# Two-layer transformer block: four token mixers and a gated feed-forward network

A Trainium2 kernel in Tile, and a series of changes to it. Each change is traced through the code, then its result is given.

Each of the `DEPTH` layers runs `mixing`, which computes a gated recurrence, a state-space scan and two attention branches, and then a feed-forward part over the 22 hidden blocks of `HID`. Matrix operands are kept as an F32R high part and a low part, and `mm3` sums three TensorE matmuls per 128-row chunk into one PSUM bank. The last layer forms most of its up projection in `up2`, where `seven` uses seven products of sub-blocks and `t_sums` prepares the sums of the activations. VectorE, ScalarE and GpSimd split operands and do the elementwise work, and the first two empty PSUM, while DMAs load weights through the rotating slots of the pool `wt`. Accesses to tiles are tracked, so the scheduler orders each reader behind its writer and each new tile of a tag behind the release of the tile whose slot it takes.

## The inputs

The reference program's inputs, by name, type and shape:

~~~text
x: float32 [1, 512, 1024]
c: float32 [1, 1024]
ctx: float32 [1, 256, 1024]
c_ctx: float32 [1024]
ada_w: float32 [2, 1024, 6144]
ada_b: float32 [2, 6144]
w_in: float32 [2, 1024, 7688]
hgrn_lb: float32 [2, 2, 256]
hgrn_norm: float32 [2, 256]
ssd_conv_w: float32 [2, 5, 768]
ssd_conv_b: float32 [2, 768]
ssd_dt_bias: float32 [2, 2, 4]
ssd_a_log: float32 [2, 2, 4]
ssd_d: float32 [2, 4]
ssd_norm: float32 [2, 256]
na_rpb: float32 [2, 4, 15, 31]
q_norm: float32 [2, 64]
k_norm: float32 [2, 64]
w_branch: float32 [2, 4, 256, 1024]
w_out: float32 [2, 1024, 1024]
ln1_g: float32 [2, 1024]
ln1_b: float32 [2, 1024]
ffn_w_up: float32 [2, 1024, 5632]
ffn_w_down: float32 [2, 2816, 1024]
ln2_g: float32 [2, 1024]
ln2_b: float32 [2, 1024]
~~~

## The kernel

This version passes the check below. Parts that the changes do not touch are left out, as marked.

~~~python
import math
from contextlib import ExitStack
import numpy as np
import concourse.bass as bass
import concourse.tile as tile
from concourse import mybir
from concourse._compat import with_exitstack
from concourse.masks import make_identity
F32 = mybir.dt.float32
F32R = mybir.dt.float32r
U8 = mybir.dt.uint8
I32 = mybir.dt.int32
AF = mybir.ActivationFunctionType
ALU = mybir.AluOpType
AX = mybir.AxisListType
PSUM = bass.MemoryType.PSUM
DRAM = bass.MemoryType.DRAM
P = 128
D = 1024
KT = D // P
NL = 512
NC_ = 256
NT = NL + NC_
TI = NT // P
DEPTH = 2
NP = (4, 2, 3)
FILL0 = (9, 3, 1, 0, 1, 1)
FILL1 = (12, 2, 1, 0, 1, 1)
GRID_W = 64
HID = 2816
IN_COLS = 7688
ALPHA = (2.0 * DEPTH) ** 0.25
EPS = 1e-6
NEG = -1.0e30
O_AQ, O_AFF, O_AFB, O_AV, O_AG = 0, 256, 512, 768, 1024
O_BZ, O_BX, O_DT = 1280, 1536, 2304
O_CQ, O_CK, O_CV = 2312, 2568, 2824
O_DQ, O_DK, O_GATE = 3080, 3336, 3592
_c2 = -(0.5 ** (1 / 3))
_c1 = (-_c2 / 2) ** (1 / 3)
RS = (-((_c1 / 2) ** (1 / 3)), _c1, _c2)
RS_GUESS = float(1597463007 + math.log2(-RS[0]) * 2 ** 23 - 2 ** 31)
LEVELS = (64, 32, 16, 8, 4, 2, 1)
# ... lines 44 to 73 left out
def block_kernel(ctx, tc, t, out, dbg=None):
# ... lines 75 to 77 left out
    def mark(label):
        cur[0] = label
        dbg.get("mark", lambda label: None)(label)
    kp = ctx.enter_context(tc.tile_pool(name="kp", bufs=1))
    wt = ctx.enter_context(tc.tile_pool(name="wt", bufs=1))
    sm = ctx.enter_context(tc.tile_pool(name="sm", bufs=2))
    ps = ctx.enter_context(tc.tile_pool(name="ps", bufs=1, space=PSUM))
    dr = ctx.enter_context(tc.tile_pool(name="dr", bufs=1, space=DRAM))
    uid = [0]
    def nm(s):
        uid[0] += 1
        return f"{s}_{uid[0]}"
    def pm():
        return ps.tile([P, 512], F32, tag="pm", name=nm("pm"), bufs=2)
    def pl():
        return ps.tile([P, 512], F32, tag="pl", name=nm("pl"), bufs=2)
    def pq():
        return ps.tile([P, 512], F32, tag="pq", name=nm("pq"), bufs=3)
    pw_n = [0]
    def pw():
        pw_n[0] += 1
        return pl() if pw_n[0] % 2 else pq()
    def pacc():
        return ps.tile([P, 512], F32, tag="po", name=nm("po"), bufs=1)
    mm = nc.tensor.matmul
    ident = kp.tile([P, P], F32, name="ident")
    make_identity(nc, ident)
    masks = kp.tile([P, 6, 64], U8, name="masks")
    tri = kp.tile([P, 6, P], F32, name="tri")
    rope = kp.tile([P, NL // P, 2, 2, 16], F32, name="rope")
    colmask = kp.tile([P, 3, 32], F32, name="colmask")
    U, LGT, LGE, ULT, ONES, OBLK = (tri[:, n, :] for n in range(6))
    eps = kp.tile([P, 1], F32, name="eps")
    nc.vector.memset(eps, EPS)
    eps4 = kp.tile([P, 1], F32, name="eps4")
    nc.vector.memset(eps4, 4.0 * EPS)
    mhalf = kp.tile([P, 1], F32, name="mhalf")
    nc.vector.memset(mhalf, -0.5)
    NV = 60 + 12 + 4 + 4 + 8
    vec = kp.tile([P, NV], F32, name="vec")
# ... lines 118 to 132 left out
    def convw(l, j, c):
        n = (l * 5 + j) * 6 + c
        return vec[:, n:n + 1]
    def convb(l, c):
        return vec[:, 60 + l * 6 + c:61 + l * 6 + c]
    def hnorm(l, c):
        return vec[:, 72 + l * 2 + c:73 + l * 2 + c]
    def snorm(l, c):
        return vec[:, 76 + l * 2 + c:77 + l * 2 + c]
    lbc = kp.tile([P, 3, 4], F32, name="lbc")
    def lower_bounds():
        e = sm.tile([P, 2, 2, 2], F32, tag="lb1", name=nm("lb1"))
        m = sm.tile([P, 2, 2], F32, tag="lb2", name=nm("lb2"))
# ... lines 146 to 150 left out
        s = sm.tile([P, 2, 2], F32, tag="lb3", name=nm("lb3"))
        nc.vector.tensor_tensor(s, e[:, :, 0, :], e[:, :, 1, :], op=ALU.add)
        nc.vector.reciprocal(s, s)
        f = sm.tile([P, 2, 2], F32, tag="lb4", name=nm("lb4"))
# ... lines 155 to 159 left out
    tiny = kp.tile([P, 1], F32, name="tiny")
    nc.vector.memset(tiny, 1e-18)
    WN = 1056
    def wload(src, a, b):
        wf = wt.tile([P, WN], F32, tag="wf", name=nm("wf"), bufs=2)
        wh = wt.tile([P, WN], F32R, tag="wh", name=nm("wh"), bufs=4)
        wl = wt.tile([P, WN], F32R, tag="wl", name=nm("wl"), bufs=4)
        n = 0
        for s in (src if isinstance(src, list) else [src]):
            k = s.shape[-1]
            nc.sync.dma_start(wf[:, :a * b].rearrange("p (a b) -> p a b", a=a)[:, :, n:n + k], s)
            n += k
        assert n == b
        nc.gpsimd.tensor_scalar(wh[:, :a * b], wf[:, :a * b], 1.0, 0.0, op0=ALU.mult, op1=ALU.add)
        nc.vector.tensor_tensor(wl[:, :a * b], wf[:, :a * b], wh[:, :a * b].bitcast(F32), op=ALU.subtract)
        return (wh[:, :a * b].rearrange("p (a b) -> p a b", a=a),
                wl[:, :a * b].rearrange("p (a b) -> p a b", a=a))
    def wchunk(w, cols, r0=0, nk=8):
        b = sum(n for _, n in cols)
        res = []
        for k0 in range(0, nk, 4):
            a = min(4, nk - k0)
            rows = w[r0 + k0 * P:r0 + (k0 + a) * P, :]
            src = [rows[:, c0:c0 + n].rearrange("(k p) c -> p k c", p=P) for c0, n in cols]
            h_, l_ = wload(src, a, b)
            for k in range(a):
                res.append((h_[:, k, :], l_[:, k, :]))
        pieces(ahead["n"], ahead["lim"])
        return res
    def mm3(po, lhs, rhs):
        n = len(lhs)
        for k in range(n):
            (ah, al), (bh, bl) = lhs[k], rhs[k]
            mm(po, ah, bh, start=(k == 0), stop=False)
            mm(po, ah, bl, start=False, stop=False)
            mm(po, al, bh, start=False, stop=(k == n - 1))
    pair = {"n": 0}
    def split(x):
        if pair["n"] % 2 == 0:
            pair["h"] = wt.tile([P, WN], F32R, tag="wh", name=nm("wh"), bufs=4)
            pair["l"] = wt.tile([P, WN], F32R, tag="wl", name=nm("wl"), bufs=4)
        c = 512 * (pair["n"] % 2)
        pair["n"] += 1
        hi, lo = (pair[q][:, c:c + 512].rearrange("p (k c) -> p k c", k=4) for q in "hl")
        nc.scalar.copy(hi, x)
        nc.vector.tensor_tensor(lo, x, hi.bitcast(F32), op=ALU.subtract)
        return [(hi[:, k], lo[:, k]) for k in range(4)]
    def t_sums(f, B, T):
        V = nc.vector
        for q, x in zip((11, 12, 22, 21), f):
            (nc.gpsimd if q in (11, 21) else V).tensor_tensor(x, B[q][0].bitcast(F32), B[q][1].bitcast(F32), op=ALU.add)
        f11, f12, f22, f21 = f
        def put(n, x):
            nc.scalar.copy(T[n][0], x)
            V.tensor_tensor(T[n][1], x, T[n][0].bitcast(F32), op=ALU.subtract)
        V.tensor_tensor(f11, f12, f11, op=ALU.subtract)
        put(1, f11)
        V.tensor_tensor(f12, f22, f12, op=ALU.subtract)
        V.tensor_tensor(f22, f22, f11, op=ALU.subtract)
        put(2, f22)
        V.tensor_tensor(f21, f22, f21, op=ALU.subtract)
        put(4, f21)
        put(3, f12)
    def seven(raw, F, cp, out_):
        V, G, A = nc.vector, nc.gpsimd, nc.scalar
        n = cp[0].shape[-1]
        a11, a12, a21, a22 = (raw[:, 4 * k:4 * k + 4, m * P:(m + 1) * P] for m in range(2) for k in range(2))
        p1, u2, u3, p5 = cp
        def product(L, name):
            po = pw()[:, :n]
            mm3(po, L, F[name])
            return po
        L1 = split(a11)
        A.copy(p1, product(L1, "11"))
        L22 = split(a22)
        V.tensor_tensor(a22, a21, a22, op=ALU.add)
        A.copy(p5, product(split(a22), "t1"))
        G.tensor_tensor(a21, a11, a21, op=ALU.subtract)
        V.tensor_tensor(a11, a22, a11, op=ALU.subtract)
        V.tensor_tensor(u2, p1, product(split(a11), "t2"), op=ALU.add)
        L3 = split(a21)
        z = product(L22, "t4")
        V.tensor_tensor(u3, u2, product(L3, "t3"), op=ALU.add)
        G.tensor_tensor(u2, u2, p5, op=ALU.add)
        G.tensor_tensor(out_[3], u3, p5, op=ALU.add)
        V.tensor_tensor(out_[2], u3, z, op=ALU.subtract)
        L4 = split(a12)
        V.tensor_tensor(out_[0], p1, product(L4, "21"), op=ALU.add)
        G.tensor_tensor(a12, a12, a11, op=ALU.subtract)
        V.tensor_tensor(out_[1], u2, product(split(a12), "22"), op=ALU.add)
    CG = (0, NC_)
    LG = (NC_, NT)
    class H:
        def __init__(self, tl, nk):
            self.t = tl
            self.nk = nk
        def sl(self, c0, c1, k0=0, nk=None):
            nk = nk or self.nk
            return [(self.t[:, 0, k, c0:c1], self.t[:, 1, k, c0:c1]) for k in range(k0, k0 + nk)]
    def new_h(pool):
        return H(pool.tile([P, 2, KT, NT], F32R, tag="h", name=nm("h"), bufs=1), KT)
    def cm(W, col, h, groups, ps_=None):
        w = [(a[:, col:col + P], b[:, col:col + P]) for a, b in W]
        for g in groups:
# ... lines 264 to 266 left out
    def tm(W, col, n, h, i):
        po = pl()[:, :n]
        mm3(po, h.sl(i * P, (i + 1) * P), [(a[:, col:col + n], b[:, col:col + n]) for a, b in W])
        return po
    cT = kp.tile([P, KT, 16, 2], F32, name="cT")
    modc = {v: kp.tile([P, DEPTH, KT, 2], F32, name=f"modc{v}") for v in (0, 1, 3, 4)}
    garow = kp.tile([P, 256], F32, name="garow")
    def load_c(tp):
        cv = tp.tile([16, P], F32, name="cv")
        nc.sync.dma_start(cv[0:8, :], t["c"].rearrange("o (k p) -> (o k) p", p=P))
        nc.sync.dma_start(cv[8:16, :], t["c_ctx"].rearrange("(k p) -> k p", p=P))
        cs = tp.tile([16, P], F32, name="cs")
# ... lines 279 to 310 left out
    def pieces(n, until=(DEPTH, 0)):
        was = cur[0]
        while n > 0:
            if not ahead["todo"] or ahead["todo"][0] >= until:
                return
            if ahead["gen"] is None:
                ahead["gen"] = ada(*ahead["todo"][0])
            if next(ahead["gen"], 0) == 0:
                ahead["gen"] = None
                ahead["todo"].pop(0)
            else:
                n -= 1
            mark(was)
    def ada_to(l, v):
        pieces(10 ** 6, (l, v))
        if ahead["gen"] is not None:
            l, v = ahead["todo"][0]
            pieces(10 ** 6, (l, v + 1))
    def ada_tiles(w, b):
        ada_to(0, 0)
        ahead.update(w=w, b=b)
    def ada_w():
        return wt.tile([P, WN], F32, tag="wf", name=nm("wa"), bufs=2)[:, :D]
    def shift_scale(l, which):
        b, a = (modc[0], modc[1]) if which == 1 else (modc[3], modc[4])
        return (lambda k, s: a[:, l, k, s:s + 1], lambda k, s: b[:, l, k, s:s + 1])
    def gate_row(pool, l, which, s):
        g = pool.tile([P, D], F32, tag=f"grow{s}", name=nm("grow"), bufs=1)
        row = garow
        for hf in range(2):
            po = pm()
            for j in range(2):
                q = 32 * (2 * hf + j) + s
                mm(po[:, j * 256:(j + 1) * 256], ident[:, q:q + 1].to_broadcast([P, P]), row, start=True, stop=True)
            nc.scalar.copy(g[:, hf * 512:(hf + 1) * 512], po)
        return g
    def rsqrt(z, v, q):
        V = nc.vector
# ... lines 349 to 357 left out
    def rsqrt1(z, v):
        nc.gpsimd.tensor_tensor(z, v, mhalf, op=ALU.pow)
    def ln_stats(src, st=None):
        if st is None:
            st = sm.tile([P, 2, 6], F32, tag="st", name=nm("st"))
            for hf in range(2):
                nc.vector.bn_stats(st[:, hf, :], src[:, hf * 512:(hf + 1) * 512])
        mv = sm.tile([P, 5], F32, tag="mv", name=nm("mv"))
# ... lines 366 to 369 left out
    def ln_apply(dst, src):
        m, rs = ln_stats(src)
        nb = sm.tile([P, 1], F32, tag="nb", name=nm("nb"))
        nc.vector.scalar_tensor_tensor(nb, m, -1.0, rs, op0=ALU.mult, op1=ALU.mult)
        nc.scalar.activation(dst, src, AF.Identity, scale=rs, bias=nb)
    def modulate(tp, h, i, xhs, fs, nd=0):
        s = 1 if i < 2 else 0
        for k2 in range(0, KT, 2):
            hf = tp.tile([P, 2, 2 * P], F32, tag="hf", name=nm("hf"), bufs=2)
# ... lines 379 to 392 left out
    def dump(name, ap):
        if name in dbg:
            nc.sync.dma_start(dbg[name], ap)
    def bcast_dram(ap1, n):
        return ap1.broadcast_to([P, n])
    def mixing(l, h, hpool, W0):
# ... lines 399 to 405 left out
        with tc.tile_pool(name=f"mx{l}", bufs=1, reuse_waits="tile") as mp:
            GB = 1552
            def g6(name, dt=F32):
                return mp.tile([P, GB], dt, tag="g", name=nm(name), bufs=12)
            def s2(shape):
                n = int(np.prod(shape[1:]))
                tl = mp.tile([P, 512], F32, tag="s", name=nm("s"), bufs=11)[:, :n]
                if len(shape) == 2:
                    return tl
                names = ["a", "b", "c", "d"][:len(shape) - 1]
                return tl.rearrange(f"p ({' '.join(names)}) -> p {' '.join(names)}", **dict(zip(names, shape[1:])))
            def small(shape, name, dt=F32, bufs=2):
                return mp.tile(shape, dt, tag=name, name=nm(name), bufs=bufs)
            def tu(tl):
                return tl[:, :1536].rearrange("p (i u s) -> p i u s", i=6, u=2)
            def au(tl):
                return tl[:, :1536].rearrange("p (a s) -> p a s", a=12)
            def tiles_of(tl, g, u):
                return tu(tl)[:, g[0] // P:g[1] // P, u, :]
            def t3(ap):
                return ap.rearrange("p (i s) -> p i s", s=P)
            outs = {}
# ... lines 428 to 432 left out
            def hgrn_cols():
                mark("hgrn_cols")
                q, kf, kb, v = (g6(n) for n in ("aq", "akf", "akb", "av"))
                W = W0[0]
# ... lines 437 to 454 left out
                W = wchunk(w_in, [(O_AFB, 256)])
# ... lines 456 to 459 left out
                W = wchunk(w_in, [(O_AV, 256), (O_DT, 8)])
# ... lines 461 to 465 left out
            def hgrn_gate():
                mark("hgrn_gate")
                sp = dr.tile([2, P, NT], F32, tag=f"asp{l}", name=f"asp{l}")
                W = wchunk(w_in, [(O_AG, 256)])
                for u in range(2):
                    st = mp.tile([P, NT], F32, tag="gs", name=nm("ag"), bufs=2)
# ... lines 472 to 477 left out
            def hgrn(q, kf, kb, v):
# ... lines 479 to 481 left out
                for d, tl in ((0, kf), (1, kb)):
                    gl = g6("agl")[:, :1548].rearrange("p (a s) -> p a s", a=12)
                    B = g6("aB")[:, :1548].rearrange("p (a s) -> p a s", a=12)
# ... lines 485 to 503 left out
                S = []
# ... lines 505 to 541 left out
                for i2 in range(i0, TI, 2):
# ... lines 543 to 545 left out
                    def scores(pr, k_, q_, off=0):
                        for a in range(4):
                            for b in range(2):
                                kb_, qb_ = slice(b * 64, b * 64 + 64), slice((b ^ off) * 64, (b ^ off) * 64 + 64)
                                for hh in range(2):
                                    sl = slice(hh * 64, hh * 64 + 64)
                                    mm(pr[hh][kb_, a * 64:(a + 1) * 64], k_[sl, a, kb_], q_[sl, a, qb_], start=True, stop=True)
                        return [x[:, :256].rearrange("p (a s) -> p a s", a=4) for x in pr]
                    def block(x, b, off=0):
                        return x[b * 64:b * 64 + 64, :, (b ^ off) * 64:(b ^ off) * 64 + 64]
                    for li, hlf in enumerate(LEVELS):
                        E = [s2([P, 4, P]) for _ in range(2)]
                        nb = 64 // hlf
                        def vw(ap):
                            return ap.rearrange("p a (n w s) -> p a n w s", w=2, s=hlf)
# ... lines 561 to 576 left out
                        for hh in range(2):
# ... lines 578 to 580 left out
                            elif li == 1:
                                nc.scalar.copy(D2[:, hh], pr[hh])
                            else:
                                nc.vector.copy_predicated(D2[:, hh], masks[:, li - 2:li - 1, :].to_broadcast([P, 4, 64]), pr[hh])
                    kd = s2([P, 4, P])
                    nc.gpsimd.tensor_tensor(kd, au(kf)[:, a1:a1 + 4], au(kb)[:, a1:a1 + 4], op=ALU.add)
                    pr = scores([pm(), pm()], kd, au(q)[:, a1:a1 + 4])
                    for hh in range(2):
                        nc.vector.copy_predicated(D2[:, hh], masks[:, 5:6, :].to_broadcast([P, 4, 64]), pr[hh])
                        for b in range(2):
                            nc.gpsimd.tensor_copy(block(sc[hh], b), D2[b * 64:b * 64 + 64, hh])
                    qs = []
                    for d, B in ((0, Bf), (1, Bb)):
                        e = s2([P, 4, P])
                        if d == 0:
                            nc.scalar.activation(e, B[:, a1:a1 + 4, 1:129], AF.Exp)
                        else:
                            nc.vector.tensor_tensor(e, B[:, a1:a1 + 4, 128:129].to_broadcast([P, 4, P]), B[:, a1:a1 + 4, 0:128], op=ALU.subtract)
                            nc.scalar.activation(e, e, AF.Exp)
                        nc.gpsimd.tensor_tensor(e, e, au(q)[:, a1:a1 + 4], op=ALU.mult)
# ... lines 601 to 630 left out
                for u in range(2):
                    oo = tu(o)[:, i0:, u, :]
                    nc.vector.scalar_tensor_tensor(oo, oo, hnorm(l, u), t3(sg_[:, u, i0 * P:]), op0=ALU.mult, op1=ALU.mult)
                    split_out(ob, u, oo, i0)
            def split_out(ob, u, src, ia):
                hi, lo = (x[:, u, ia * P:].rearrange("p (i s) -> p i s", s=P) for x in ob)
                nc.gpsimd.tensor_scalar(hi, src, 1.0, 0.0, op0=ALU.mult, op1=ALU.add)
                nc.vector.tensor_tensor(lo, src, hi.bitcast(F32), op=ALU.subtract)
            def ssd_cols():
                mark("ssd_cols")
                res = []
                RW = 776
                for n in range(3):
                    W = wchunk(w_in, [(O_BX + n * 256, 256)])
                    gs_ = qg if n == 2 else both
                    raw = g6("braw")
                    r3 = raw[:, :2 * RW].rearrange("p (u s) -> p u s", u=2)
                    nc.gpsimd.memset(r3[:, :, 0:2], 0.0)
                    nc.gpsimd.memset(r3[:, :, 258:262], 0.0)
                    nc.gpsimd.memset(r3[:, :, 774:776], 0.0)
                    xo = g6("bxc")
                    x3 = xo[:, :1544].rearrange("p (u s) -> p u s", u=2)
                    p0 = 0 if gs_ is both else 260
                    for u in range(2):
                        for po, g in cm(W, u * P, h, gs_, pw):
                            d0 = 2 if g is CG else 262
                            nc.scalar.copy(r3[:, u, d0:d0 + g[1] - g[0]], po)
                        c = n * 2 + u
                        y = x3[:, u, p0:772]
                        nc.scalar.activation(y, r3[:, u, p0:772], AF.Identity, scale=convw(l, 0, c), bias=convb(l, c))
                        for j in range(1, 5):
                            nc.vector.scalar_tensor_tensor(y, r3[:, u, p0 + j:772 + j], convw(l, j, c), y, op0=ALU.mult, op1=ALU.add)
                        nc.scalar.activation(y, y, AF.Silu)
                    res.append(x3)
                return res
            def ssd_gate():
                mark("ssd_gate")
                z = g6("bz")
                W = wchunk(w_in, [(O_BZ, 256)])
# ... lines 670 to 675 left out
            def tc_of(i):
                return i * P if i < 2 else 260 + (i - 2) * P
            def ssd_steps(dtr):
# ... lines 679 to 685 left out
                def dh(n):
                    return par[:, n, :].rearrange("p (d h) -> p d h", d=2).unsqueeze(2).to_broadcast(sh)
# ... lines 688 to 690 left out
                V = nc.vector
# ... lines 692 to 719 left out
            def ssd(xc, steps):
# ... lines 721 to 733 left out
                V = nc.vector
                Sd = [g6("bS0"), g6("bS1")]
                S4 = [s[:, :1536].rearrange("p (i h e) -> p i h e", i=TI, h=4) for s in Sd]
                for d in range(2):
                    order = [0, 1, 2, 3, 4] if d == 0 else [1, 0, 5, 4, 3]
                    nxt = order[1:] + [5 if d == 0 else 2]
                    for n, i in enumerate(order):
                        xw = s2([P, 4, 64])
                        nc.gpsimd.tensor_tensor(xw, xt3[:, i].rearrange("p (h e) -> p h e", h=4),
                                                ex[:, 2 + d, i, :].unsqueeze(2).to_broadcast([P, 4, 64]), op=ALU.mult)
                        po = pm()
                        for gq in range(2):
# ... lines 746 to 757 left out
                for i in qtiles:
                    c0 = tc_of(i)
                    bc4 = [P, 4, P]
                    G = [s2(bc4) for _ in range(2)]
                    M = s2(bc4)
                    for hd in range(4):
                        nc.gpsimd.tensor_scalar(G[0][:, hd], U, g[:, 0, i, hd:hd + 1], 0.0, op0=ALU.mult, op1=ALU.add)
                        nc.scalar.activation(G[1][:, hd], LGE, AF.Copy, scale=g[:, 1, i, hd:hd + 1])
                    pe_ = pq()
                    mm(pe_, LGT, G[0].rearrange("p h s -> p (h s)"), start=True, stop=False)
                    mm(pe_, ULT, G[1].rearrange("p h s -> p (h s)"), start=False, stop=True)
                    for hd in range(4):
                        nc.gpsimd.tensor_scalar(M[:, hd], U, dt[:, 0, i, hd:hd + 1], 0.0, op0=ALU.mult, op1=ALU.add)
                        nc.vector.scalar_tensor_tensor(M[:, hd], LGE, dt[:, 1, i, hd:hd + 1], M[:, hd], op0=ALU.mult, op1=ALU.add)
                    Ew = G[0]
                    nc.scalar.activation(Ew.rearrange("p h s -> p (h s)"), pe_, AF.Exp)
# ... lines 774 to 809 left out
                    for u in range(2):
                        nc.vector.tensor_scalar(of[:, u], po[:, u * P:(u + 1) * P], snorm(l, u), None, op0=ALU.mult)
                    hi, lo = (x[:, :, i * P:(i + 1) * P] for x in ob)
                    nc.gpsimd.tensor_scalar(hi, of, 1.0, 0.0, op0=ALU.mult, op1=ALU.add)
                    nc.vector.tensor_tensor(lo, of, hi.bitcast(F32), op=ALU.subtract)
            def attend(n_out, u, i2, qk, va):
                lat = i2 >= 2
                V = nc.vector
                both_ = range(2)
                sc = [pq().rearrange("p (j s) -> p j s", j=2) for _ in both_]
                ms = [(small([P, 2, 2], "atm", bufs=4), small([P, 2, 2], "ats", bufs=4)) for _ in both_]
                Pcs = [s2([P, 2, 256]) for _ in both_]
                Pls = [[], []]
                for j in range(2):
                    for hh in both_:
                        qk(sc[hh][:, j], hh, i2 + j, 0, 256)
                for hh in both_:
                    V.tensor_reduce(ms[hh][0][:, :, 0], sc[hh], axis=AX.X, op=ALU.max)
                for j in range(2):
                    sl_ = [pq(), pl()] if lat else []
                    for hh in both_[:len(sl_)]:
                        qk(sl_[hh], hh, i2 + j, 256, 768)
                    for hh in both_:
                        m, s = ms[hh]
                        if lat:
                            V.tensor_reduce(m[:, j, 1:2], sl_[hh], axis=AX.X, op=ALU.max)
                            V.tensor_tensor(m[:, j, 0:1], m[:, j, 0:1], m[:, j, 1:2], op=ALU.max)
                        V.tensor_scalar(m[:, j, 0:1], m[:, j, 0:1], -1.0, None, op0=ALU.mult)
                        nc.scalar.activation(Pcs[hh][:, j], sc[hh][:, j], AF.Exp, bias=m[:, j, 0:1], accum_out=s[:, j, 0:1])
                        if lat:
                            Pls[hh].append(s2([P, 512]))
                            nc.scalar.activation(Pls[hh][j], sl_[hh], AF.Exp, bias=m[:, j, 0:1], accum_out=s[:, j, 1:2])
                PT = []
                for hh in both_:
                    (_, s), Pc, Pl = ms[hh], Pcs[hh], Pls[hh]
                    if lat:
                        V.tensor_tensor(s[:, :, 0], s[:, :, 0], s[:, :, 1], op=ALU.add)
                    V.reciprocal(s[:, :, 0], s[:, :, 0])
                    for j in range(2):
                        nc.gpsimd.tensor_scalar(Pc[:, j], Pc[:, j], s[:, j, 0:1], 0.0, op0=ALU.mult, op1=ALU.add)
                        if lat:
                            V.tensor_scalar(Pl[j], Pl[j], s[:, j, 0:1], None, op0=ALU.mult)
                    pts, T = [], []
                    for b in range(3 if lat else 1):
                        pt = pm()
                        for k in range(2):
                            for j in range(2):
                                x = Pc[:, j, k * P:(k + 1) * P] if b == 0 else Pl[j][:, (2 * b - 2 + k) * P:(2 * b - 1 + k) * P]
                                nc.tensor.transpose(pt[:, (2 * k + j) * P:(2 * k + j + 1) * P], x, ident)
                        pts.append(pt)
                        if b != 1:
                            for n, pt in list(enumerate(pts))[-2 if b else 0:]:
                                T_ = Pl[n - 1] if n else Pc.rearrange("p j s -> p (j s)")
                                (nc.scalar.copy if n == 1 else V.tensor_copy)(T_, pt)
                                T += [T_[:, 0:256], T_[:, 256:512]]
                    PT.append(T)
                po = pacc()[:, :256]
                nk = len(PT[0])
                for k in range(nk):
                    for hh in range(2):
                        mm(po[hh * 64:hh * 64 + 64, :], va(hh, k), PT[hh][k], start=(k == 0), stop=(k == nk - 1))
                hi, lo = (x[:, u, i2 * P:i2 * P + 256] for x in outs[n_out])
                nc.scalar.copy(hi, po)
                V.tensor_tensor(lo, po, hi.bitcast(F32), op=ALU.subtract)
            def attend_near(n_out, u, i2, qk, va, bias):
                V = nc.vector
# ... lines 876 to 891 left out
                PT = []
                for hh in both_:
# ... lines 894 to 904 left out
                    T = []
# ... lines 906 to 922 left out
            KC = (0, 8, 24, 32)
            def na_cols():
# ... lines 925 to 933 left out
                W = wchunk(w_in, [(O_CV, 256)])
# ... lines 935 to 947 left out
                W = wchunk(w_in, [(O_CQ, 256)])
# ... lines 949 to 955 left out
                W = wchunk(w_in, [(O_CK, 256)])
# ... lines 957 to 959 left out
                return q3, k3, tiles, raw
            def na(q3, k3, vt, raw, fill):
                mark("na")
                new_out(2)
                for u in range(2):
# ... lines 965 to 970 left out
                    def bias(hh, i):
                        return tl[:, hh, (0, 1, 1, 2)[i - 2]].rearrange("p r c -> p (r c)")
                    def qk_ctx(out_, hh, i, c0, c1):
                        rows = slice(hh * 64, hh * 64 + 64)
                        mm(out_, q3[rows, u, i * P:(i + 1) * P], k3[rows, u, c0:c1], start=True, stop=True)
                    def qk_all(out_, hh, i):
                        qk_ctx(out_[:, 0:256], hh, i, 0, 256)
                    def qk_near(out_, hh, i):
                        rows = slice(hh * 64, hh * 64 + 64)
                        keys = k3[rows, u, NC_:].rearrange("p (r c) -> p r c", c=64)[:, :, KC[i - 2]:KC[i - 2] + 32]
                        mm(out_[:, 256:512], q3[rows, u, i * P:(i + 1) * P], keys, start=True, stop=True)
                    def va(hh, kt, i=None):
                        return vt[kt if i is None else 2 * i - 2 + kt][:, (2 * u + hh) * 64:(2 * u + hh + 1) * 64]
# ... lines 984 to 990 left out
            def gqa(fill, fill2):
# ... lines 992 to 1000 left out
                V = nc.vector
                q4 = g6("dq4")[:, :1536].rearrange("p (i h e) -> p i h e", i=TI, h=4)
                W = wchunk(w_in, [(O_DK, 256)])
# ... lines 1004 to 1007 left out
                W = wchunk(w_in, [(O_DQ, 256)])
# ... lines 1009 to 1011 left out
                for i in range(TI):
# ... lines 1013 to 1024 left out
                    if h0 == 0:
                        V.tensor_tensor(x[:, 0:4], q4[:, i], r[:, 0:4].unsqueeze(2).to_broadcast([P, 4, 64]), op=ALU.mult)
                    V.tensor_tensor(x[:, 4:6], k2[:, i], r[:, 4:6].unsqueeze(2).to_broadcast([P, 2, 64]), op=ALU.mult)
                    if h0 == 0:
                        V.scalar_tensor_tensor(x[:, 0:4], x[:, 0:4], 0.125, nw[:, 0:1, :].to_broadcast([P, 4, 64]), op0=ALU.mult, op1=ALU.mult)
                    nc.gpsimd.tensor_tensor(x[:, 4:6], x[:, 4:6], nw[:, 1:2, :].to_broadcast([P, 2, 64]), op=ALU.mult)
                    if i >= 2:
                        yf = s2([P, 384])
                        y = yf.rearrange("p (h r w e) -> p h r w e", h=6, r=2, w=2)
                        x5 = x.rearrange("p h (r w e) -> p h r w e", r=2, w=2)
                        cs = rope[:, i - 2, 0].unsqueeze(1).to_broadcast([P, 6, 2, 16])
                        sn = rope[:, i - 2, 1].unsqueeze(1).to_broadcast([P, 6, 2, 16])
                        t1, t2 = (sq.rearrange("p h (a e) -> p (h a e)", a=2)[:, n * 192:n * 192 + 192].rearrange("p (h r e) -> p h r e", h=6, r=2) for n in range(2))
                        V.tensor_tensor(y[:, :, :, 0], x5[:, :, :, 0], cs, op=ALU.mult)
                        nc.gpsimd.tensor_tensor(t1, x5[:, :, :, 1], sn, op=ALU.mult)
                        V.tensor_tensor(y[:, :, :, 0], y[:, :, :, 0], t1, op=ALU.subtract)
                        V.tensor_tensor(y[:, :, :, 1], x5[:, :, :, 1], cs, op=ALU.mult)
                        nc.gpsimd.tensor_tensor(t2, x5[:, :, :, 0], sn, op=ALU.mult)
                        V.tensor_tensor(y[:, :, :, 1], y[:, :, :, 1], t2, op=ALU.add)
                        yv = yf.rearrange("p (h e) -> p h e", h=6)
                    else:
# ... lines 1046 to 1060 left out
                for u in range(2):
                    def qk(out_, hh, i, c0, c1):
                        rows = slice(hh * 64, hh * 64 + 64)
                        mm(out_, qS[rows, u, i * P:(i + 1) * P], kS[rows, u, c0:c1], start=True, stop=True)
                    def va(hh, kt):
                        return v[:, kt, u * 64:u * 64 + 64]
# ... lines 1067 to 1070 left out
            gsp = dr.tile([4, 8, P, NT], F32, tag=f"gsp{l}", name=f"gsp{l}")
            glo, ghi = qg[0][0], NT
            GW = {}
            def gate_unit(n, j):
# ... lines 1075 to 1077 left out
                sg = mp.tile([P, NT], F32, tag="gs", name=nm("gs"), bufs=2)
# ... lines 1079 to 1082 left out
            FILL = (FILL0, FILL1)[l]
            def fill(k=1):
                for _ in range(k):
                    if units:
                        gate_unit(*units.pop(0))
            ada_tiles(ada_w, lambda: mp.tile([P, 256], F32, tag="ab", name=nm("ab"), bufs=2))
# ... lines 1089 to 1112 left out
            for jp in range(4):
                W = wchunk(wb, [(jp * 256, 256)])
                for jj in range(2):
                    j = jp * 2 + jj
                    acc = {}
                    for n2 in range(2):
                        sg = g6("gld")[:, :1536].rearrange("p (n s) -> p n s", n=2)
                        nc.sync.dma_start(sg[:, :, glo:ghi], gsp[2 * n2:2 * n2 + 2, j, :, glo:ghi].rearrange("n p s -> p n s"))
                        for n in (2 * n2, 2 * n2 + 1):
                            w = [(a[:, jj * P:(jj + 1) * P], b[:, jj * P:(jj + 1) * P]) for a, b in W[2 * n:2 * n + 2]]
                            for g in qg:
                                po = (pl if g is CG else pq)()[:, :g[1] - g[0]]
                                mm3(po, w, [(outs[n][0][:, k, g[0]:g[1]], outs[n][1][:, k, g[0]:g[1]]) for k in range(2)])
                                tq = s2([P, g[1] - g[0]])
                                nc.vector.scalar_tensor_tensor(tq, sg[:, n % 2, g[0]:g[1]], 1.0, po, op0=ALU.add, op1=ALU.mult)
                                if g in acc:
                                    (nc.vector if g is CG else nc.gpsimd).tensor_tensor(tq, tq, acc[g], op=ALU.add)
                                acc[g] = tq
                    for g in qg:
                        hi = y.t[:, 0, j, g[0]:g[1]]
                        nc.scalar.activation(hi, acc[g], AF.Copy, scale=0.5)
                        nc.vector.scalar_tensor_tensor(y.t[:, 1, j, g[0]:g[1]], acc[g], 0.5, hi.bitcast(F32), op0=ALU.mult, op1=ALU.subtract)
        return y
    def to_tokens(pool, l, which, X, W_of, lhs_of, nk, tiles_, first, final, grows, fin, following):
        def part(t_, W, q):
# ... lines 1138 to 1142 left out
            tmp = pool.tile([P, 256], F32, tag="tmp", name=nm("tmpo"), bufs=2)
            nc.vector.tensor_tensor(tmp, po, g[:, cs], op=ALU.mult)
            if first and not (final and q > 1):
                nc.vector.scalar_tensor_tensor(X[t_][:, cs], X[t_][:, cs], ALPHA, tmp, op0=ALU.mult, op1=ALU.add)
            else:
                nc.gpsimd.tensor_tensor(X[t_][:, cs], X[t_][:, cs], tmp, op=ALU.add)
            if final:
                nc.vector.bn_stats(st[t_][:, q, :], X[t_][:, cs])
        st = {t_: sm.tile([P, 4, 6], F32, tag="st4", name=nm("st4"), bufs=TI) for t_ in tiles_} if final else None
        for q in range(2 if final else 4):
            W = W_of(q)
# ... lines 1154 to 1177 left out
    hg = tc.tile_pool(name="h0", bufs=1, reuse_waits="tile")
    hpool = hg.__enter__()
    h = new_h(hpool)
    with tc.tile_pool(name="st", bufs=1, reuse_waits="tile") as tp:
        load_c(tp)
        def load_x(i):
            x0 = tp.tile([P, D], F32, tag="x0", name=nm("x0"), bufs=TI)
# ... lines 1185 to 1187 left out
        def load_a(q):
            A = {}
            for k4 in range(2):
                for v in range(2):
                    A[v, k4] = tp.tile([P, 4, 256], F32, tag="wa", name=nm("wa"), bufs=10)
# ... lines 1193 to 1196 left out
        ab = tp.tile([P, 4, P], F32, name="ab0")
# ... lines 1198 to 1201 left out
        w_in = t["w_in"][0]
        def wpart(c0, k0):
            a, b = wload([w_in[k0 * P:(k0 + 4) * P, c0:c0 + 256].rearrange("(k p) c -> p k c", p=P)], 4, 256)
            return [(a[:, k, :], b[:, k, :]) for k in range(4)]
        def mod_vectors(q):
# ... lines 1207 to 1214 left out
            mo = tp.tile([P, P], F32, tag="mo", name=nm("mo"), bufs=2)
# ... lines 1216 to 1220 left out
        def mod_latent(q):
            for k in (2 * q, 2 * q + 1):
# ... lines 1223 to 1225 left out
                hf = tp.tile([P, NL], F32, tag="hfl", name=nm("hf"), bufs=4)
# ... lines 1227 to 1230 left out
        def mod_context(q):
            po = pm()
            hf = tp.tile([P, NL], F32, tag="hfl", name=nm("hf"), bufs=4)
# ... lines 1234 to 1255 left out
        A = [load_a(0)]
# ... lines 1257 to 1280 left out
    xdram = dr.tile([NL, D], F32, tag="xd", name="xdram")
    for l in range(DEPTH):
# ... lines 1283 to 1289 left out
        with tc.tile_pool(name=f"ff{l}", bufs=1, reuse_waits="tile") as fp:
            if last:
                h2 = new_h(fp)
            else:
                hg2 = tc.tile_pool(name=f"h{l + 1}", bufs=1, side="right", reuse_waits="tile")
# ... lines 1295 to 1297 left out
            X = {}
            for i in tiles_:
                X[i] = fp.tile([P, D], F32, tag=f"x{i}", name=nm("x"))
# ... lines 1301 to 1305 left out
            def rows_of(w):
                gr = fp.tile([P, D], F32, tag="lng", name=nm("lng"), bufs=1)
                br = fp.tile([P, D], F32, tag="lnb", name=nm("lnb"), bufs=1)
                nc.scalar.dma_start(gr, bcast_dram(t[f"ln{w}_g"][l:l + 1, :], D))
                nc.scalar.dma_start(br, bcast_dram(t[f"ln{w}_b"][l:l + 1, :], D))
                return gr, br
            def post(t_, gr, br, st, total=None):
                m, rs = ln_stats(X[t_], st)
                nc.vector.scalar_tensor_tensor(X[t_], X[t_], m, gr, op0=ALU.subtract, op1=ALU.mult)
                nc.vector.scalar_tensor_tensor(X[t_], X[t_], rs, br, op0=ALU.mult, op1=ALU.add, accum_out=total)
            xhs = []
            def norm_mod(t_, hdst, f, z):
                V = nc.vector
                xh = fp.tile([P, D], F32, tag="u", name=nm("xh"), bufs=2)
# ... lines 1320 to 1329 left out
            ada_tiles(ada_w, lambda: fp.tile([P, 256], F32, tag="ab", name=nm("ab"), bufs=1))
            gr, br = rows_of(1)
            grows = [gate_row(fp, l, 1, s) if not (last and s == 1) else None for s in range(2)]
            def fin1(t_, st):
                mark('fin1')
                z = sm.tile([P, 5], F32, tag="z", name=nm("z"))
# ... lines 1336 to 1338 left out
            def w_up(n):
                return wchunk(t["ffn_w_up"][l], [(n * P, P), (HID + n * P, P)])
# ... lines 1341 to 1344 left out
            gr, br = rows_of(2)
            grows = [gate_row(fp, l, 2, s) if not (last and s == 1) else None for s in range(2)]
            groups = [LG] if last else [LG, CG]
            parts = [(0, 8), (8, 8), (16, 6)] if last else [(0, 8), (8, 7), (15, 7)]
            hn = None
            F = {}
            def up2(kk):
                if not F:
                    Nl = NL // 2
                    cols = (slice(NC_, NC_ + Nl), slice(NC_ + Nl, NT))
                    B = {10 * k + n: [h2.t[:, q, 4 * k - 4:4 * k, cols[n - 1]] for q in range(2)] for k in (1, 2) for n in (1, 2)}
                    T = {n: [x.t[:, q, k:k + 4, :NC_] for q in range(2)] for n, (x, k) in zip((1, 2, 3, 4), ((h2, 0), (h2, 4), (a, 0), (a, 4)))}
                    f = [x[:, c:c + 1024] for x in (fp.tile([P, 2048], F32, tag="wx", name=nm("wx"), bufs=WX) for _ in range(2)) for c in (0, 1024)]
                    t_sums([x.rearrange("p (k s) -> p k s", k=4) for x in f], B, T)
                    for name, x in [(str(q), B[q]) for q in (11, 21, 22)] + [(f"t{n}", T[n]) for n in T]:
                        F[name] = [(x[0][:, k], x[1][:, k]) for k in range(4)]
                sg = fp.tile([P, D], F32, tag="u", name=nm("sg"), bufs=2)
                o4 = sg.rearrange("p (q s) -> p q s", q=4)
                for gu in range(2):
                    c0 = gu * HID + (k0 + kk) * P
                    raw = fp.tile([P, 2048], F32, tag="wx", name=nm("wx"), bufs=WX).rearrange("p (k c) -> p k c", k=8)
                    for k in (0, 4):
                        nc.sync.dma_start(raw[:, k:k + 4], t["ffn_w_up"][l, k * P:(k + 4) * P, c0:c0 + 256].rearrange("(k p) c -> p k c", p=P))
                    cm_ = [fp.tile([P, 2, 2 * P], F32, tag="hf", name=nm("cp"), bufs=2) for _ in range(2)]
                    cp = [x[:, q] for x in cm_ for q in range(2)]
                    seven(raw, F, cp, cp if gu else [o4[:, q] for q in range(4)])
                    for m in range(2):
                        s_, c_ = o4[:, 2 * m:2 * m + 2], cm_[m]
                        if not gu:
                            nc.scalar.activation(s_, s_, AF.Silu)
                        else:
                            nc.gpsimd.tensor_tensor(s_, c_, s_, op=ALU.mult)
                            s_ = s_.rearrange("p n s -> p (n s)")
                            hi = a.t[:, 0, kk + m, NC_:]
                            nc.scalar.copy(hi, s_)
                            nc.vector.tensor_tensor(a.t[:, 1, kk + m, NC_:], s_, hi.bitcast(F32), op=ALU.subtract)
            WX = 2
            a = None
            for pi_, (k0, nk) in enumerate(parts):
                if a is None or not last:
                    a = new_h(hpool)
                mark('up')
                Wu, ut = {}, {}
                def up(kk, gs_):
                    if kk not in Wu:
                        Wu[kk] = w_up(k0 + kk) if pi_ or kk > 1 else Wn[kk]
                        ut[kk] = fp.tile([P, D], F32, tag="u", name=nm("sg"), bufs=2)
                    sg = {}
                    for po, g in cm(Wu[kk], 0, h2, gs_, pw):
                        sg[g] = ut[kk][:, g[0]:g[1]]
                        nc.scalar.activation(sg[g], po, AF.Silu)
                    for po, g in cm(Wu[kk], P, h2, gs_, pw):
                        nc.vector.tensor_tensor(sg[g], po, sg[g], op=ALU.mult)
                        hi = a.t[:, 0, kk, g[0]:g[1]]
                        nc.scalar.copy(hi, sg[g])
                        nc.vector.tensor_tensor(a.t[:, 1, kk, g[0]:g[1]], sg[g], hi.bitcast(F32), op=ALU.subtract)
                if pi_ == 0:
                    for g in ((NC_, 512), (512, NT)) + (() if last else (CG,)):
                        up(0, [g])
                        up(1, [g])
                if last:
                    for kk in range(0 if pi_ else 2, nk, 2):
                        up2(kk)
                else:
                    for kk in range(0 if pi_ else 2, nk):
                        up(kk, groups)
                if not last and pi_ == 1:
                    ada_to(l + 1, 2)
                    fsn = shift_scale(l + 1, 1)
                if pi_ == 1:
                    ahead["n"] = 0
                final = pi_ == 2
                if final and not last:
                    hn_box = []
                def fin2(t_, st):
                    mark('fin2')
                    z = None if last else sm.tile([P, 5], F32, tag="z", name=nm("z"))
# ... lines 1422 to 1436 left out
_INS = ['x', 'c', 'ctx', 'c_ctx', 'ada_w', 'ada_b', 'w_in', 'hgrn_lb', 'hgrn_norm', 'ssd_conv_w', 'ssd_conv_b',
        'ssd_dt_bias', 'ssd_a_log', 'ssd_d', 'ssd_norm', 'q_norm', 'k_norm', 'w_branch', 'w_out', 'ln1_g', 'ln1_b',
        'ffn_w_up', 'ffn_w_down', 'ln2_g', 'ln2_b']
_OUTS = [((1, 512, 1024), 'float32')]
# ... lines 1441 to 1445 left out
def kernel(**inputs):
# ... lines 1447 to 1451 left out
    for name, a in host.items():
        arrays[f"in_{name}_dram"] = a
        args[name] = nc.dram_tensor(f"in_{name}_dram", a.shape, mybir.dt.from_np(a.dtype), kind="ExternalInput").ap()
    shape, dtype = _OUTS[0]
    o = nc.dram_tensor("out_0_dram", shape, mybir.dt.from_np(np.dtype(dtype)), kind="ExternalOutput").ap()
# ... lines 1457 to 1461 left out
~~~

## The check

Each version is built for the chip and then run in the instruction-level simulator with its race detector on. The run must end, and the outputs must be finite and agree with the reference within bounds. A version can fail by a data race (a PSUM bank conflict among them), a semaphore race, a deadlock, NaN or inf, wrong values, a read of memory that it has not written, or a refusal by the build. The simulator fills memory that was never written with NaN and refuses most reads of bytes that still belong to an earlier tile. Tile gives a tile its slot at its first write; tiles of one tag take their slots in the order in which the code first writes them, while other ready work may be reordered; a deadlock over slots is found when the kernel is built.

## Change 1, to the kernel above

~~~diff
--- before.py
+++ after.py
@@ -1345,44 +1345,10 @@
             gr, br = rows_of(2)
             grows = [gate_row(fp, l, 2, s) if not (last and s == 1) else None for s in range(2)]
             groups = [LG] if last else [LG, CG]
-            parts = [(0, 8), (8, 8), (16, 6)] if last else [(0, 8), (8, 7), (15, 7)]
+            parts = [(0, 8), (8, 7), (15, 7)]
             hn = None
-            F = {}
-            def up2(kk):
-                if not F:
-                    Nl = NL // 2
-                    cols = (slice(NC_, NC_ + Nl), slice(NC_ + Nl, NT))
-                    B = {10 * k + n: [h2.t[:, q, 4 * k - 4:4 * k, cols[n - 1]] for q in range(2)] for k in (1, 2) for n in (1, 2)}
-                    T = {n: [x.t[:, q, k:k + 4, :NC_] for q in range(2)] for n, (x, k) in zip((1, 2, 3, 4), ((h2, 0), (h2, 4), (a, 0), (a, 4)))}
-                    f = [x[:, c:c + 1024] for x in (fp.tile([P, 2048], F32, tag="wx", name=nm("wx"), bufs=WX) for _ in range(2)) for c in (0, 1024)]
-                    t_sums([x.rearrange("p (k s) -> p k s", k=4) for x in f], B, T)
-                    for name, x in [(str(q), B[q]) for q in (11, 21, 22)] + [(f"t{n}", T[n]) for n in T]:
-                        F[name] = [(x[0][:, k], x[1][:, k]) for k in range(4)]
-                sg = fp.tile([P, D], F32, tag="u", name=nm("sg"), bufs=2)
-                o4 = sg.rearrange("p (q s) -> p q s", q=4)
-                for gu in range(2):
-                    c0 = gu * HID + (k0 + kk) * P
-                    raw = fp.tile([P, 2048], F32, tag="wx", name=nm("wx"), bufs=WX).rearrange("p (k c) -> p k c", k=8)
-                    for k in (0, 4):
-                        nc.sync.dma_start(raw[:, k:k + 4], t["ffn_w_up"][l, k * P:(k + 4) * P, c0:c0 + 256].rearrange("(k p) c -> p k c", p=P))
-                    cm_ = [fp.tile([P, 2, 2 * P], F32, tag="hf", name=nm("cp"), bufs=2) for _ in range(2)]
-                    cp = [x[:, q] for x in cm_ for q in range(2)]
-                    seven(raw, F, cp, cp if gu else [o4[:, q] for q in range(4)])
-                    for m in range(2):
-                        s_, c_ = o4[:, 2 * m:2 * m + 2], cm_[m]
-                        if not gu:
-                            nc.scalar.activation(s_, s_, AF.Silu)
-                        else:
-                            nc.gpsimd.tensor_tensor(s_, c_, s_, op=ALU.mult)
-                            s_ = s_.rearrange("p n s -> p (n s)")
-                            hi = a.t[:, 0, kk + m, NC_:]
-                            nc.scalar.copy(hi, s_)
-                            nc.vector.tensor_tensor(a.t[:, 1, kk + m, NC_:], s_, hi.bitcast(F32), op=ALU.subtract)
-            WX = 2
-            a = None
             for pi_, (k0, nk) in enumerate(parts):
-                if a is None or not last:
-                    a = new_h(hpool)
+                a = new_h(hpool)
                 mark('up')
                 Wu, ut = {}, {}
                 def up(kk, gs_):
@@ -1402,12 +1368,8 @@
                     for g in ((NC_, 512), (512, NT)) + (() if last else (CG,)):
                         up(0, [g])
                         up(1, [g])
-                if last:
-                    for kk in range(0 if pi_ else 2, nk, 2):
-                        up2(kk)
-                else:
-                    for kk in range(0 if pi_ else 2, nk):
-                        up(kk, groups)
+                for kk in range(0 if pi_ else 2, nk):
+                    up(kk, groups)
                 if not last and pi_ == 1:
                     ada_to(l + 1, 2)
                     fsn = shift_scale(l + 1, 1)
~~~

The last layer drops the seven-product path `up2`, uses the same `parts` as the other layer, runs `up` for every block, and takes a new `a` from `hpool` for each part. Two things are to be checked: whether the single "h" slot of `hpool` is free when each new `a` is first written, and whether `up` with `groups` writes every part of `a` that the down projection reads.

`new_h` takes its tile with `tag="h"` and `bufs=1`. A new `a` needs the slot at its first write, inside `up`, and the slot comes free when every access of the earlier `a` is done. After `a = new_h(hpool)` the name means the new tile, so the accesses of the earlier one stand before it in the code and none needs the new one. What kept one `a` in use across parts were the `T` areas `(a, 0), (a, 4)` held in `F`, and they leave with `up2`. The wait for the slot always ends.

The parts hold 8 + 7 + 7 = 22 blocks, and 22 * 128 = 2816 = `HID`. Part 0 writes blocks 0 and 1 over `(NC_, 512), (512, NT)` and blocks 2 to 7 over `LG`; the other parts write blocks 0 to 6. For each block the `up` calls fill `a.t[:, 0, kk, ...]` and `a.t[:, 1, kk, ...]` for columns 256 to 767. The context columns stay unwritten, but `grows` holds `None` for `s == 1` in the last layer, whose output is the 512 latent tokens. Everything that is read has been written.

Verdict: it passes the check.

Result: the version passed the check.

## Change 2, on top of change 1

~~~diff
--- before.py
+++ after.py
@@ -193,60 +193,6 @@
             mm(po, ah, bh, start=(k == 0), stop=False)
             mm(po, ah, bl, start=False, stop=False)
             mm(po, al, bh, start=False, stop=(k == n - 1))
-    pair = {"n": 0}
-    def split(x):
-        if pair["n"] % 2 == 0:
-            pair["h"] = wt.tile([P, WN], F32R, tag="wh", name=nm("wh"), bufs=4)
-            pair["l"] = wt.tile([P, WN], F32R, tag="wl", name=nm("wl"), bufs=4)
-        c = 512 * (pair["n"] % 2)
-        pair["n"] += 1
-        hi, lo = (pair[q][:, c:c + 512].rearrange("p (k c) -> p k c", k=4) for q in "hl")
-        nc.scalar.copy(hi, x)
-        nc.vector.tensor_tensor(lo, x, hi.bitcast(F32), op=ALU.subtract)
-        return [(hi[:, k], lo[:, k]) for k in range(4)]
-    def t_sums(f, B, T):
-        V = nc.vector
-        for q, x in zip((11, 12, 22, 21), f):
-            (nc.gpsimd if q in (11, 21) else V).tensor_tensor(x, B[q][0].bitcast(F32), B[q][1].bitcast(F32), op=ALU.add)
-        f11, f12, f22, f21 = f
-        def put(n, x):
-            nc.scalar.copy(T[n][0], x)
-            V.tensor_tensor(T[n][1], x, T[n][0].bitcast(F32), op=ALU.subtract)
-        V.tensor_tensor(f11, f12, f11, op=ALU.subtract)
-        put(1, f11)
-        V.tensor_tensor(f12, f22, f12, op=ALU.subtract)
-        V.tensor_tensor(f22, f22, f11, op=ALU.subtract)
-        put(2, f22)
-        V.tensor_tensor(f21, f22, f21, op=ALU.subtract)
-        put(4, f21)
-        put(3, f12)
-    def seven(raw, F, cp, out_):
-        V, G, A = nc.vector, nc.gpsimd, nc.scalar
-        n = cp[0].shape[-1]
-        a11, a12, a21, a22 = (raw[:, 4 * k:4 * k + 4, m * P:(m + 1) * P] for m in range(2) for k in range(2))
-        p1, u2, u3, p5 = cp
-        def product(L, name):
-            po = pw()[:, :n]
-            mm3(po, L, F[name])
-            return po
-        L1 = split(a11)
-        A.copy(p1, product(L1, "11"))
-        L22 = split(a22)
-        V.tensor_tensor(a22, a21, a22, op=ALU.add)
-        A.copy(p5, product(split(a22), "t1"))
-        G.tensor_tensor(a21, a11, a21, op=ALU.subtract)
-        V.tensor_tensor(a11, a22, a11, op=ALU.subtract)
-        V.tensor_tensor(u2, p1, product(split(a11), "t2"), op=ALU.add)
-        L3 = split(a21)
-        z = product(L22, "t4")
-        V.tensor_tensor(u3, u2, product(L3, "t3"), op=ALU.add)
-        G.tensor_tensor(u2, u2, p5, op=ALU.add)
-        G.tensor_tensor(out_[3], u3, p5, op=ALU.add)
-        V.tensor_tensor(out_[2], u3, z, op=ALU.subtract)
-        L4 = split(a12)
-        V.tensor_tensor(out_[0], p1, product(L4, "21"), op=ALU.add)
-        G.tensor_tensor(a12, a12, a11, op=ALU.subtract)
-        V.tensor_tensor(out_[1], u2, product(split(a12), "22"), op=ALU.add)
     CG = (0, NC_)
     LG = (NC_, NT)
     class H:
@@ -761,13 +707,13 @@
                     G = [s2(bc4) for _ in range(2)]
                     M = s2(bc4)
                     for hd in range(4):
-                        nc.gpsimd.tensor_scalar(G[0][:, hd], U, g[:, 0, i, hd:hd + 1], 0.0, op0=ALU.mult, op1=ALU.add)
+                        nc.scalar.activation(G[0][:, hd], U, AF.Copy, scale=g[:, 0, i, hd:hd + 1])
                         nc.scalar.activation(G[1][:, hd], LGE, AF.Copy, scale=g[:, 1, i, hd:hd + 1])
                     pe_ = pq()
                     mm(pe_, LGT, G[0].rearrange("p h s -> p (h s)"), start=True, stop=False)
                     mm(pe_, ULT, G[1].rearrange("p h s -> p (h s)"), start=False, stop=True)
                     for hd in range(4):
-                        nc.gpsimd.tensor_scalar(M[:, hd], U, dt[:, 0, i, hd:hd + 1], 0.0, op0=ALU.mult, op1=ALU.add)
+                        nc.scalar.activation(M[:, hd], U, AF.Copy, scale=dt[:, 0, i, hd:hd + 1])
                         nc.vector.scalar_tensor_tensor(M[:, hd], LGE, dt[:, 1, i, hd:hd + 1], M[:, hd], op0=ALU.mult, op1=ALU.add)
                     Ew = G[0]
                     nc.scalar.activation(Ew.rearrange("p h s -> p (h s)"), pe_, AF.Exp)
~~~

The functions `split`, `t_sums` and `seven` and the dictionary `pair` are removed, and the products of `U` that fill `G[0]` and `M` move from GpSimd to ScalarE activations with a per-partition scale. Two things are to be checked: whether no remaining code calls a removed name, and whether the `AF.Copy` activations give `G[0]` and `M` the same values before the matmuls and the in-place update read them.

In the kernel above, `seven` and `t_sums` are called from `up2`, `split` is called from `seven`, and `pair` is read and set in `split`. The version it starts from has no `up2`: its layers call `up`, which uses `cm` and `nc.scalar.copy`. `split_out` is a separate function inside `mixing` and stays. The removed names form one chain that hung from `up2`.

An ACTIVATE computes `func(scale * in + bias)`, as the Trainium skill's page "ScalarE: Activation LUTs" states, and takes a per-partition scale. With `AF.Copy` the result is `U` times the `[P, 1]` column of `g` or `dt`; the replaced instruction multiplied by the same column and added 0.0. The fp32 product is the same, and adding 0.0 can change at most the sign of a zero.

The loop over `hd` writes 4 * 128 = 512 columns of `G[0]`, and `mm(pe_, LGT, ...)` reads all 512, so it waits for all four writes. Each `M[:, hd]` is written before `nc.vector.scalar_tensor_tensor` updates that same slice, a tracked read after write between two engines. `Ew = G[0]` is overwritten only behind the matmul's read.

Verdict: it passes the check.

Result: the version passed the check.

## Change 3, on top of change 2

~~~diff
--- before.py
+++ after.py
@@ -707,13 +707,13 @@
                     G = [s2(bc4) for _ in range(2)]
                     M = s2(bc4)
                     for hd in range(4):
-                        nc.scalar.activation(G[0][:, hd], U, AF.Copy, scale=g[:, 0, i, hd:hd + 1])
+                        nc.gpsimd.tensor_scalar(G[0][:, hd], U, g[:, 0, i, hd:hd + 1], 0.0, op0=ALU.mult, op1=ALU.add)
                         nc.scalar.activation(G[1][:, hd], LGE, AF.Copy, scale=g[:, 1, i, hd:hd + 1])
                     pe_ = pq()
                     mm(pe_, LGT, G[0].rearrange("p h s -> p (h s)"), start=True, stop=False)
                     mm(pe_, ULT, G[1].rearrange("p h s -> p (h s)"), start=False, stop=True)
                     for hd in range(4):
-                        nc.scalar.activation(M[:, hd], U, AF.Copy, scale=dt[:, 0, i, hd:hd + 1])
+                        nc.gpsimd.tensor_scalar(M[:, hd], U, dt[:, 0, i, hd:hd + 1], 0.0, op0=ALU.mult, op1=ALU.add)
                         nc.vector.scalar_tensor_tensor(M[:, hd], LGE, dt[:, 1, i, hd:hd + 1], M[:, hd], op0=ALU.mult, op1=ALU.add)
                     Ew = G[0]
                     nc.scalar.activation(Ew.rearrange("p h s -> p (h s)"), pe_, AF.Exp)
~~~

The products of `U` that fill `G[0]` and `M` in `ssd` move from ScalarE activations to GpSimd `tensor_scalar` instructions. Two things are to be checked: whether every operand of the GpSimd instructions lies in memory that engine can reach and yields the same values, and whether `G[0]` and `M` are fully written before the matmul into `pe_` and the VectorE update of `M` read them.

GpSimd has no access to PSUM. `G` and `M` come from `s2`, which cuts tiles of the pool `mp`, and `U` is a slice of `tri` in `kp`; both pools are opened without `space=PSUM` and lie in SBUF. The columns `g[:, 0, i, hd:hd + 1]` and `dt[:, 0, i, hd:hd + 1]` are ones that the printed kernel, which passes the check, already hands to GpSimd in these two lines. The instruction forms `U` times the column and adds 0.0; the activation formed the scaled copy. The values agree, since at most the sign of a zero differs and a zero adds nothing to either sum.

Four writes of 128 columns fill the 512 columns of `G[0]`, and `mm(pe_, LGT, G[0]...)` reads all of them, so TensorE waits for the four GpSimd completions. `pe_` itself is touched by TensorE and then by the Exp on ScalarE. Each `M[:, hd]` is written by GpSimd in the line before VectorE reads and rewrites it, a tracked dependency on that slice. The tag "s" keeps its tiles, their order and its 11 slots.

Verdict: it passes the check.

Result: the version passed the check.

## Change 4, to the kernel above

~~~diff
--- before.py
+++ after.py
@@ -186,22 +186,25 @@
                 res.append((h_[:, k, :], l_[:, k, :]))
         pieces(ahead["n"], ahead["lim"])
         return res
-    def mm3(po, lhs, rhs):
+    def mm3(po, lhs, rhs, first=True):
         n = len(lhs)
         for k in range(n):
             (ah, al), (bh, bl) = lhs[k], rhs[k]
-            mm(po, ah, bh, start=(k == 0), stop=False)
+            mm(po, ah, bh, start=(first and k == 0), stop=False)
             mm(po, ah, bl, start=False, stop=False)
             mm(po, al, bh, start=False, stop=(k == n - 1))
     pair = {"n": 0}
-    def split(x):
+    def split(x, hi_on):
         if pair["n"] % 2 == 0:
             pair["h"] = wt.tile([P, WN], F32R, tag="wh", name=nm("wh"), bufs=4)
             pair["l"] = wt.tile([P, WN], F32R, tag="wl", name=nm("wl"), bufs=4)
         c = 512 * (pair["n"] % 2)
         pair["n"] += 1
         hi, lo = (pair[q][:, c:c + 512].rearrange("p (k c) -> p k c", k=4) for q in "hl")
-        nc.scalar.copy(hi, x)
+        if hi_on is nc.scalar:
+            nc.scalar.copy(hi, x)
+        else:
+            hi_on.tensor_scalar(hi, x, 1.0, 0.0, op0=ALU.mult, op1=ALU.add)
         nc.vector.tensor_tensor(lo, x, hi.bitcast(F32), op=ALU.subtract)
         return [(hi[:, k], lo[:, k]) for k in range(4)]
     def t_sums(f, B, T):
@@ -225,28 +228,33 @@
         n = cp[0].shape[-1]
         a11, a12, a21, a22 = (raw[:, 4 * k:4 * k + 4, m * P:(m + 1) * P] for m in range(2) for k in range(2))
         p1, u2, u3, p5 = cp
-        def product(L, name):
-            po = pw()[:, :n]
-            mm3(po, L, F[name])
-            return po
-        L1 = split(a11)
-        A.copy(p1, product(L1, "11"))
-        L22 = split(a22)
+        X, Y, Z, W = (pw()[:, :n] for _ in range(4))
+        L1 = split(a11, G)
+        mm3(X, L1, F["11"])
+        A.copy(p1, X)
+        L22 = split(a22, G)
         V.tensor_tensor(a22, a21, a22, op=ALU.add)
-        A.copy(p5, product(split(a22), "t1"))
+        L = split(a22, A)
+        mm3(Y, L, F["t1"])
+        A.copy(p5, Y)
         G.tensor_tensor(a21, a11, a21, op=ALU.subtract)
         V.tensor_tensor(a11, a22, a11, op=ALU.subtract)
-        V.tensor_tensor(u2, p1, product(split(a11), "t2"), op=ALU.add)
-        L3 = split(a21)
-        z = product(L22, "t4")
-        V.tensor_tensor(u3, u2, product(L3, "t3"), op=ALU.add)
-        G.tensor_tensor(u2, u2, p5, op=ALU.add)
+        L = split(a11, A)
+        mm3(X, L, F["t2"], False)
+        A.copy(u2, X)
+        mm3(Z, L22, F["t4"])
+        L = split(a21, A)
+        mm3(X, L, F["t3"], False)
+        A.copy(u3, X)
+        L = split(a12, G)
+        mm3(W, L, F["21"])
         G.tensor_tensor(out_[3], u3, p5, op=ALU.add)
-        V.tensor_tensor(out_[2], u3, z, op=ALU.subtract)
-        L4 = split(a12)
-        V.tensor_tensor(out_[0], p1, product(L4, "21"), op=ALU.add)
+        V.tensor_tensor(out_[2], u3, Z, op=ALU.subtract)
+        V.tensor_tensor(out_[0], p1, W, op=ALU.add)
         G.tensor_tensor(a12, a12, a11, op=ALU.subtract)
-        V.tensor_tensor(out_[1], u2, product(split(a12), "22"), op=ALU.add)
+        L = split(a12, A)
+        mm3(Y, L, F["22"], False)
+        V.tensor_tensor(out_[1], u2, Y, op=ALU.add)
     CG = (0, NC_)
     LG = (NC_, NT)
     class H:
@@ -1354,7 +1362,7 @@
                     cols = (slice(NC_, NC_ + Nl), slice(NC_ + Nl, NT))
                     B = {10 * k + n: [h2.t[:, q, 4 * k - 4:4 * k, cols[n - 1]] for q in range(2)] for k in (1, 2) for n in (1, 2)}
                     T = {n: [x.t[:, q, k:k + 4, :NC_] for q in range(2)] for n, (x, k) in zip((1, 2, 3, 4), ((h2, 0), (h2, 4), (a, 0), (a, 4)))}
-                    f = [x[:, c:c + 1024] for x in (fp.tile([P, 2048], F32, tag="wx", name=nm("wx"), bufs=WX) for _ in range(2)) for c in (0, 1024)]
+                    f = [fp.tile([P, 2048], F32, tag="wx", name=nm("wx"), bufs=WX)[:, c:c + 1024] for _ in range(2) for c in (0, 1024)]
                     t_sums([x.rearrange("p (k s) -> p k s", k=4) for x in f], B, T)
                     for name, x in [(str(q), B[q]) for q in (11, 21, 22)] + [(f"t{n}", T[n]) for n in T]:
                         F[name] = [(x[0][:, k], x[1][:, k]) for k in range(4)]
~~~

`seven` now accumulates several products in the PSUM tiles `X` and `Y` through `mm3`'s new `first` argument, `split` takes its copy engine, and `f` uses four "wx" tiles. Two things are to be checked: whether `X` and `Y` keep sums and written-bits across the reads between products, and whether the `WX` slots of "wx" can serve all the tiles that `t_sums` keeps in use together.

`X`, `Y`, `Z` and `W` come from four `pw()` calls, which alternate `pl()` and `pq()`, so each tag gives two tiles and has at least two slots. Each tile is `[P, 512]` fp32, one whole 2 KiB bank, so no other tile's start clears its bits. `mm3(X, L1, F["11"])` starts the bank; on the chip the later calls with `False` find the bits set and add. Reads by `A.copy` leave the bits alone, as the Trainium skill's page "PSUM — Partial Sum Buffer" states. On the chip the sums in `X` and `Y` hold.

Before `seven` is first called, `up2` builds `f` with `fp.tile(...)` in the element expression: 2 * 2 = 4 tiles of "wx", against `WX = 2`. `t_sums` first writes f11, f12, f22, f21 in that order. f11 and f12 hold both slots, and the write of f22 waits.

`V.tensor_tensor(f22, f22, f11, op=ALU.subtract)` still reads f11, and `V.tensor_tensor(f12, f22, f12, op=ALU.subtract)` still reads f12. Both need f22, which needs a slot that cannot be freed before they complete. The build ends in that deadlock.

Verdict: it deadlocks.

Result: the version deadlocked.

~~~text
DeadlockException: Deadlock detected!
Tile wf_2953_21908 (needed by I-21911, InstDMACopy from kernel.py::170) is waiting for a slot of tag 'wf' of pool 'wt' (bufs=2); all of that tag's slots are held by wf_2939_21784, wf_2942_21790.
Tile wx_2850_20983 (needed by I-20987, InstTensorTensor from kernel.py::213) is waiting for a slot of tag 'wx' of pool 'ff1' (bufs=2); all of that tag's slots are held by wx_2848_20981, wx_2849_20982.
If the tiles on a line above must be live at the same time, raise bufs= for their tag or give some of them another tag.
  line 1465, in kernel: with tile.TileContext(nc, schedule_with_timeline_sim=True) as tc:
~~~
